# A change to a kernel

A Trainium2 kernel in raw Bass. Each change is traced through the code before it is run; then its result is given, and at the end why.

## The inputs

From the reference program:

~~~python
D_MODEL = 1024
BATCH = 1
SEQ = 1024
DEPTH = 1
GRID_W = 64
CTX_LEN = 256
N_FOURIER_GROUPS = 4
FOURIER_GROUP_W = 128
FOURIER_W = N_FOURIER_GROUPS * FOURIER_GROUP_W
N_HEADS = 8
QK_NOPE = 64
QK_ROPE = 32
HEAD_QK = QK_NOPE + QK_ROPE
V_DIM = 64
Q_LORA = 256
KV_LORA = 128
MLA_W = N_HEADS * V_DIM
N_BRANCH = 2
D_FF = 4 * D_MODEL
D_IN = FOURIER_W + Q_LORA + KV_LORA + QK_ROPE + N_BRANCH * D_MODEL
ROPE_THETA = 10000.0
Q_BLOCK = 128
EPS = 1e-6
DEPTH_2 = 2
N_MEM = 256
D_MAIN = D_MODEL
N_POOL_GROUPS = 4
POOL_WINDOWS = (2, 4, 8, 16)
POOL_GROUP = D_MAIN // N_POOL_GROUPS
FOX_HEADS = 16
FOX_HEAD_DIM = D_MAIN // FOX_HEADS
MEM_HEADS = 4
MEM_HEAD_DIM = 128
D_MEM = MEM_HEADS * MEM_HEAD_DIM
D_MIX = D_MAIN + D_MEM
D_IN_2 = 2 * D_MIX
N_A = DEPTH_2 // 2
N_B = DEPTH_2 - N_A
ALPHA = (2 * DEPTH_2) ** 0.25
BETA = (8 * DEPTH_2) ** -0.25
LN_EPS = 1e-5
_drawn_inputs = setup_inputs
def setup_inputs(seed=0):
    out = dict(first_inputs(seed))
    for name, value in second_inputs(seed + 1).items():
        if name != "x":
            out[name + "_2"] = value
    return out
def setup_inputs(seed=0):
    import zlib
    import numpy as np
    out = dict(_drawn_inputs(seed))
    spreads = {}
    factors = {'ctx': 8.0,
     'c_ctx': 6.529,
     'norm1_g': 7.826,
     'b_gate': 8.0,
     'q_norm_g': 8.0,
     'w_qb': 3.868,
     'kv_norm_g': 8.0,
     'q_gain': 8.0,
     'k_gain': 8.0,
     'mem_2': 3.037,
     'w_mem_kv_2': 2.868,
     'pool_scale_2': 3.3}
    for name, (base, spread) in spreads.items():
        noise = np.random.default_rng([zlib.crc32(name.encode()), seed]).standard_normal(out[name].shape)
        drawn = base * np.exp(spread * noise) if base else spread * noise
        out[name] = __import__('jax').numpy.asarray(drawn.astype(out[name].dtype))
    for name, factor in factors.items():
        out[name] = (out[name] * factor).astype(out[name].dtype)
    return out
~~~

## The kernel

This version passes the check below. Parts that the changes do not touch are left out, as marked.

~~~python
import math
from contextlib import ExitStack
import concourse.bass as bass
import numpy as np
from concourse import mybir
ALU = mybir.AluOpType
ACT = mybir.ActivationFunctionType
AXX = mybir.AxisListType.X
F = mybir.dt.float32
R = mybir.dt.float32r
P = 128
T = 1024
CTX = 256
KEYS = T + CTX
D = 1024
KT = D // P
HALF = 512
PW = 1024
NH, NOPE, ROPE, VD = 8, 64, 32, 64
# ... lines 20 to 24 left out
FOX = 16
# ... lines 26 to 63 left out
def projections(h):
    i = h // 2
    if h == FOX - 1:
# ... lines 67 to 133 left out
def build(nc, d, out, upto=99, dbg=None):
    ctx = ExitStack()
    with ctx:
# ... lines 137 to 155 left out
        rs = sb("rs", [P, KEYS])
        rs0 = nc.sbuf_base - 4 * KEYS
# ... lines 158 to 161 left out
        krate, krows = small("krate", 40, [P, NH, 10]), small("krows", 120, [P, P])
        acc = sb("acc", [P, KEYS])
        accr = nc.alloc_sbuf_tensor_at("accr", [P, T], R, offset=nc.sbuf_base - 4 * KEYS)
        tmp, mrow, tmpr = [], [], []
        for i in range(2):
            tmp.append(sb(f"tmp{i}", [P, KEYS]))
            tmpr.append(nc.alloc_sbuf_tensor_at(f"tmpr{i}", [P, T], R, offset=nc.sbuf_base - 4 * KEYS))
            mrow.append(nc.alloc_sbuf_tensor_at(f"mrow{i}", [P, P], R, offset=nc.sbuf_base - 4 * CTX))
# ... lines 170 to 179 left out
        Mhi, Mlo = at("Mhi", 0, [P, KT, CTX], R), at("Mlo", 8, [P, KT, CTX], R)
        Mraw = at("Mraw", 16, [P, KT, CTX])
        Mw = [[at(f"Mw{i}{n}", (24, 32, 56)[i] + 4 * n, [P, PW], R) for n in range(2)] for i in range(3)]
        mks = [at("mks_hi", 40, [P, MH, CTX], R), at("mks_lo", 44, [P, MH, CTX], R)]
        mvs = [at("mvs_hi", 48, [P, 2, HALF], R), at("mvs_lo", 52, [P, 2, HALF], R)]
        XT = at("XT", 64, [P, KT, T])
        CT = at("CT", 96, [P, KT, CTX])
        HChi, HClo = at("HChi", 104, [P, KT, CTX], R), at("HClo", 112, [P, KT, CTX], R)
        adaE = [at(f"adaE{i}", (0, 16, 104, 138)[i], [P, 2, KT, 256]) for i in range(4)]
        adas = [at(f"adas{i}", 122 + 8 * i, [P, KT, 256]) for i in range(2)]
        erow = [rs[0:2, HALF * b:HALF * b + HALF] for b in range(2)]
        acc2 = at("acc2", 138, [P, 4096])
        ql, kvl, kr = at("ql", 64, [P, 2, T]), at("kvl", 72, [P, KEYS]), at("kr", 77, [P, KEYS])
        Fhi, Flo = at("Fhi", 90, [P, KT, FW], R), at("Flo", 106, [P, KT, FW], R)
        qnhi, qnlo = at("qnhi", 122, [P, 2, T], R), at("qnlo", 130, [P, 2, T], R)
        kvhi, kvlo = at("kvhi", 138, [P, KEYS], R), at("kvlo", 143, [P, KEYS], R)
# ... lines 196 to 199 left out
        krs = [at("kr_hi", 64, [P, KEYS], R), at("kr_lo", 69, [P, KEYS], R)]
        stg = [[at(f"stg{j}{n}", (64, 74)[j] + 4 * n, [P, T], R) for n in range(2)] for j in range(2)]
        vst = [at(f"vst{j}", (64, 74)[j], [P, NH, 2, P], R) for j in range(2)]
# ... lines 203 to 211 left out
        Ea = [[at(f"Ea{j}{n}", 64 + 20 * j + 10 * n, [P, 10, CTX], R) for n in range(2)] for j in range(2)]
        Va = [at(f"Va{j}", 104 + 5 * j, [P, 10, P], R) for j in range(2)]
        keyB = [(acc[:, 0:T], acc[:, T:KEYS]), (rs[:, 0:T], at("keyB1", 158, [P, CTX])[:, :])]
        qrate = at("qrate", 159, [P, KT, NH])
        o32 = [at(f"o32{j}", 114 + 4 * j, [P, T]) for j in range(2)]
        At = [at("At_hi", 0, [P, NG, T], R), at("At_lo", 16, [P, NG, T], R)]
        sg = [[rs[:, 0:T], acc[:, 0:T]], [at(f"sg{j}", 64 + 4 * j, [P, T])[:, :] for j in range(2)]]
# ... lines 219 to 224 left out
        pu = [rs[:, 0:T + 16], acc[:, 0:T + 16]]
# ... lines 226 to 230 left out
        Km = [[at(f"Km{j}{n}", 44 - 4 * j + n, [P, CTX], R) for n in range(2)] for j in range(2)]
# ... lines 232 to 237 left out
        SGm = rs[:, 0:T]
        maskc = tmp[1][:, KEYS - P:KEYS]
# ... lines 240 to 244 left out
        ET = [[at("ETa_hi", 36, [P, 6, CTX], R), at("ETa_lo", 42, [P, 6, CTX], R)],
              [at("ETb_hi", 80, [P, KT, CTX], R), at("ETb_lo", 88, [P, KT, CTX], R)]]
        other = tmp[0][:, T:KEYS]
        SG = (rs, acc)
# ... lines 249 to 255 left out
        ps = ctx.enter_context(nc.psum_tensor("ps", [P, 8 * HALF], F))
# ... lines 257 to 259 left out
        mk_d = scratch("mk_d", 2, 2, P, MH, CTX)
# ... lines 261 to 263 left out
        kn_d, kr_d = scratch("kn_d", 2, 4, P, KEYS), scratch("kr_d", 2, ROPE, KEYS)
        rate_d = scratch("rate_d", NH, KEYS)
        v_d = scratch("v_d", P, NH, 10, P)
        cum_d = scratch("cum_d", FOX, T)
# ... lines 268 to 270 left out
        def S(name):
            if name not in sems:
                sems[name] = ctx.enter_context(nc.semaphore(name))
            return sems[name]
# ... lines 275 to 279 left out
            if isinstance(i, int):
                t, i = t + tiles * i, 0
            n = T0[stage] + t
            eng.wait_ge(g_free[n % 2], n // 2 + 1 + (tiles // 2) * i + PRIMED["g_free"])
        def pair_of(stage, t):
            n = T0[stage] + t
            return G[n % 2], g_free[n % 2]
        def panels_done(eng, stage, per, i, j):
            eng.wait_ge(S("panel_done"), P0[stage] + per * i + j + 1)
        def pair(pe, stage, tiles, i, t):
            if isinstance(i, int):
                t, i = t + tiles * i, 0
            n = T0[stage] + t
            pe.wait_ge(g_free[n % 2], n // 2 + (tiles // 2) * i + PRIMED["g_free"])
            return G[n % 2]
        def whi_of(w, k):
            return w[:, k * HALF:(k + 1) * HALF]
        def wout_weights(kind, x):
            return (whi[x % 2], wlo[x % 2]) if kind == "w" else Mw[x % 3]
        def dft_weights(n):
            return (whi[n // 2 % 2], wlo[n // 2 % 2]) if WAVES[n] == "C" else Sw[n // 2 % 2]
        def pm_buf(g, t):
            return pa[1]
        def pool_count(g, t, s):
            return g * (g + 1) + t * (g + 1) + s + 1
        PRIMED = {"mk_stored": 1, "mv_stored": 1, "y_lo": 1, "n2_acc": 1, "g_free": 1}
        PV = ps[:, 4 * HALF:6 * HALF]
        def mm3(o, wh, wl, xh, xl, start, stop):
            nc.tensor.matmul(o, wh, xh, start=start, stop=False)
            nc.tensor.matmul(o, wh, xl, start=False, stop=False)
            return nc.tensor.matmul(o, wl, xh, start=False, stop=stop)
        def others(r0):
            return slice(64 - r0, 128 - r0)
        SLOTS = 8 * NH
        LAST_QUERIES = (slice(0, 768), slice(768, T))
        def keys_of(g):
# ... lines 316 to 321 stand in the diff
            return ORDER.index(stage) <= upto
        def sp_program(sp):
            def load_panel(stage, per, i, j):
                if isinstance(i, int):
                    j, i = j + per * i, 0
                n = P0[stage] + LEAD + j
                q = n + per * i
                sp.wait_ge(S("split"), q - 1)
                for to, of in placed(raw[n % 2], q) if isinstance(i, int) else [(raw[n % 2][:, :], d["w"][q + STREAM_GAP])]:
                    sp.dma_start(to, of).then_inc(S(f"loaded{n % 2}"), 16)
            def stream(q):
                if q < P0["gates"]:
                    return 16 + q
                if q >= P0["mlp"]:
                    return STREAM_GAP + q
                if q < P0["wout"]:
                    return 16 + STREAM_GAP + q
                kind, t = WOUT[q - P0["wout"]]
                return t if kind == "m" else 16 + STREAM_GAP + P0["wout"] + t
            def placed(buf, q):
                if P0["dft"] <= q < P0["merge"]:
                    n = q - P0["dft"]
                    return [(buf[:, :], d["w"][DFT_AT + n // 2 + (4 if WAVES[n] == "S" else 0)])]
                if P0["merge"] <= q < P0["wout"]:
                    t = q - P0["merge"]
                    return [(buf[:, 0:HALF], wf_d[t].rearrange("p b c -> p (b c)")),
                            (buf[:, HALF:PW], d["w"][16 + STREAM_GAP + q][:, HALF:PW])]
                p0 = P0["gates"]
                if q < p0:
                    return [(buf[:, :], d["w"][stream(q)])]
                g0 = 16 + p0
                if q < P0["dft"]:
                    heads = d["w"][g0:g0 + 32:4].rearrange("h p c -> p h c")
                    if q == p0 + 2:
                        return [(buf[:, HALF * k:HALF * k + HALF].rearrange("p (h c) -> p h c", c=NOPE), heads[:, :, QK * k:QK * k + NOPE]) for k in range(2)]
                    if q == p0 + 3:
# ... lines 358 to 384 left out
                h = [kq_panel(h) for h in range(FOX)].index(m)
# ... lines 386 to 421 left out
            if on("gates"):
# ... lines 423 to 437 left out
                def store_prep(n):
# ... lines 439 to 445 left out
                    for m in range(2):
                        if kind == "kctx":
                            sp.dma_start(kn_d[m].rearrange("i p c -> p i c")[:, :, T:KEYS], f32(stg[j][m][:, :]).rearrange("p (i c) -> p i c", c=CTX)).then_inc(done, 16)
# ... lines 449 to 464 left out
                for t in range(16):
# ... lines 466 to 489 left out
                    if t == 13:
                        sp.wait_ge(S("rates"), 9)
                        sp.dma_start(rate_d.rearrange("h (t p) -> (h t) p", p=P), krows[0:NH * 10, :]).then_inc(S("rate_stored"), 16)
            if on("mla"):
# ... lines 494 to 501 left out
                def head_rates(h):
                    for b, c in zip(keyB[h % 2], (slice(0, T), slice(T, KEYS))):
# ... lines 504 to 536 left out
            if on("mla"):
                for h in range(NH - 2):
# ... lines 539 to 542 left out
                    sp.wait_ge(S("ml_out"), 12 * (h + 1) - 2)
                    head_v(h + 2)
            if on("merge"):
                sp.wait_ge(S("gate_stored"), 16 * 16)
                for t in range(8):
                    if t == 0:
                        sp.wait_ge(S("ml_x"), maxima_ahead(SLOTS))
                    if t == 1:
                        sp.wait_ge(S("ml_out"), 12 * NH - 2)
# ... lines 552 to 612 left out
            if on("forget"):
# ... lines 614 to 621 left out
                sp.dma_start(cum_d, ncum[0:FOX, :]).then_inc(S("cum_stored"), 16)
# ... lines 623 to 627 left out
            if on("fox"):
# ... lines 629 to 641 left out
                for h in range(FOX):
                    if h + 1 < FOX:
# ... lines 644 to 646 left out
                    elif h + 1 < FOX:
                        load_panel("fox", 25, 0, gate_panel(h // 2 + 1))
                    if h + 1 < FOX:
# ... lines 650 to 653 left out
                sp.wait_ge(S("fx_out"), 3 * (4 * (FOX - 1) + 2) + 1)
# ... lines 655 to 666 left out
        def pool_program(gp):
            def twice(n):
                two = [P0["gates"] + 2, P0["gates"] + 3] + list(range(P0["merge"], P0["wout"])) + [P0["fox"] + kq_panel(h) for h in range(FOX)]
# ... lines 670 to 756 left out
        def pe_program(pe):
# ... lines 758 to 836 left out
            square_columns(KT, KEYS // P)
            for _ in lat0:
                pass
            norm_rows("n1c", rlat[:, KT:KEYS // P], 2, 6)
            if on("lat"):
                for t in range(1, 4):
# ... lines 843 to 845 left out
                    else:
# ... lines 847 to 850 left out
                        o = ps[:, (2 + t) * HALF:(2 + t) * HALF + CTX]
                        done(blocks(o, wh, wl, HChi, HClo, range(KT), True, True, w=CTX))
# ... lines 853 to 868 left out
            if on("gates"):
# ... lines 870 to 884 left out
                def latent_sums():
# ... lines 886 to 888 left out
                    for t in range(KEYS // P):
                        last = nc.tensor.matmul(ps[:, 5 * HALF + t:5 * HALF + t + 1], tmp[1][:, t * P:t * P + P], onesf[:, 0:1], start=True, stop=True)
                        if t == KEYS // P - 1:
# ... lines 892 to 896 left out
                    for t in range(KEYS // P):
                        last = nc.tensor.matmul(ps[:, c0 + 18 + t:c0 + 19 + t], tmp[0][NOPE:QK, t * P:t * P + P], onesf[NOPE:QK, 0:1], start=True, stop=True)
                        if t == KEYS // P - 1:
# ... lines 900 to 916 left out
                def head_tile(n):
# ... lines 918 to 928 left out
                    for c in range(2):
# ... lines 930 to 939 left out
                        elif kind == "kctx":
                            for i in range(2):
                                w = slice(P * (2 * c + i), P * (2 * c + i) + P)
                                last = mm3(o[:, CTX * i:CTX * i + CTX], KV[0][:, w], KV[1][:, w], kvhi[:, T:KEYS], kvlo[:, T:KEYS], True, True)
# ... lines 944 to 947 left out
                def square_sums(n):
# ... lines 949 to 953 left out
                    for c in range(4 if kind == "kctx" else 2):
                        if kind == "kctx":
                            row, o, cs = 16 + 2 * c, ps[0:HEAD_ROWS, 6 * HALF:6 * HALF + CTX], slice(CTX * c, CTX * c + CTX)
# ... lines 957 to 970 left out
                norm_rows("latkv", rlat, KEYS // P, 4)
# ... lines 972 to 974 left out
                for n in range(len(PREP)):
                    if n == 13:
                        pe.wait_ge(S("rates"), 7)
                        nc.tensor.transpose(ps[0:NH * 10, 6 * HALF:6 * HALF + P], krate[:, :, :].rearrange("p h t -> p (h t)"), ident[:, :]).then_inc(S("rates"), 1)
# ... lines 979 to 1036 left out
            if on("mla"):
                pe.wait_ge(S("consts"), 32)
                def scores(t):
# ... lines 1040 to 1047 left out
                    for c0, c1, o in ((0, HALF, 2 * (t % 2)), (HALF, T, 2 * (t % 2) + 1), (T, KEYS, 4)):
# ... lines 1049 to 1052 left out
                        if c0 == T and t:
                            pe.wait_ge(S("ml_x"), context_read(t - 1))
                            if t >= 4:
                                pe.wait_ge(S("ml_out"), 3 * ((t - 4) // 2) + 3)
# ... lines 1057 to 1068 left out
                def values(u):
# ... lines 1070 to 1073 left out
                    pe.wait_ge(S("ml_x"), context_read(min(2 * u + 3, SLOTS - 1)))
                    o = ps[:, 4 * HALF + CTX:5 * HALF]
# ... lines 1076 to 1078 left out
                    last.then_inc(S("ml_out"), 1)
# ... lines 1080 to 1087 left out
                for t in range(SLOTS):
# ... lines 1089 to 1095 left out
                flips(SLOTS - 1)
                inverse_rows(NH - 1, SLOTS, 0)
                values(4 * NH - 1)
            if on("merge"):
# ... lines 1100 to 1125 left out
                pe.wait_ge(S("ml_x"), maxima_ahead(SLOTS))
                attention_part(0, range(3))
                pe.wait_ge(S("ml_inv"), 3 * NH + 1)
# ... lines 1129 to 1133 left out
            if on("wout"):
# ... lines 1135 to 1137 left out
                def memory_keys(j, l, hd):
# ... lines 1139 to 1142 left out
                    done(blocks(ps[:, b:b + CTX], wh, wl, Mhi, Mlo, range(KT), True, True, w=CTX))
# ... lines 1144 to 1210 left out
            def mem_tiles(l):
                st = f"mem{l + 1}"
                for t in range(7):
                    wh, wl = panel(st, 7, 0, t)
                    o = pair(pe, st, 7, 0, t)
                    if t == 0:
                        for x in range(2):
                            if l and x == 0:
                                pe.wait_ge(S("fx_x"), CHUNKS * FOX - 2)
                            elif l:
                                pe.wait_ge(S("fx_inv"), 3 * FOX)
# ... lines 1222 to 1234 left out
            def mem_heads(l, tiles, begun):
# ... lines 1236 to 1244 left out
                def scores(u):
# ... lines 1246 to 1251 left out
                    for q in range(2):
                        c = slice(P * (2 * p + q), P * (2 * p + q) + P)
                        last = mm3(ps[:, 4 * HALF + CTX * q:4 * HALF + CTX * q + CTX], Qm[h % 2][0][:, c], Qm[h % 2][1][:, c],
                                   Km[h % 2][0][:, :], Km[h % 2][1][:, :], True, True)
                    last.then_inc(S("mem_s"), 1)
                def flips(u):
# ... lines 1258 to 1260 left out
                    for kt in range(2):
                        for q in range(2):
                            c = 6 * HALF + CTX * kt + P * q
                            last = nc.tensor.transpose(ps[:, c:c + P], Em[u % 2][:, q, P * kt:P * kt + P], ident[:, :])
                    last.then_inc(S("mem_t"), 1)
                def values(u):
# ... lines 1267 to 1270 left out
                    o = ps[:, 7 * HALF + CTX * (u % 2):7 * HALF + CTX * (u % 2) + CTX]
# ... lines 1272 to 1292 left out
            def out_proj(l):
# ... lines 1294 to 1349 left out
                for n, (b, col_) in enumerate(((6, mean), (4, var))):
                    pe.wait_ge(S("ln_col"), 4 * l + (1, 4)[n])
                    for t in range(KT):
                        c = b * HALF + P * t
                        last = nc.tensor.matmul(ps[:, c:c + P], col_[:, t:t + 1].to_broadcast([P, P]), ident[:, :], start=True, stop=True)
# ... lines 1355 to 1388 left out
            if on("fox"):
                def half_free(m, s):
# ... lines 1391 to 1397 left out
                    h = [kq_panel(h) for h in range(FOX)].index(m - 1)
# ... lines 1399 to 1452 left out
                def values(h, p):
# ... lines 1454 to 1456 left out
                    if p == 0:
                        pe.wait_ge(S(f"head_v{h % 2}"), 8 * NH + 16 * (h // 2) + 16)
                    if h or p:
                        pe.wait_ge(S("fx_out"), 3 * (4 * h + p))
                    for kt in range(n + 1):
                        c0 = P if kt == n else 0
                        for x in range(2):
                            last = nc.tensor.matmul(ps[:, 5 * HALF + c0:5 * HALF + CTX], Vx[h % 2][:, kt, :], E[x][:, kt, c0:CTX],
# ... lines 1465 to 1479 left out
                for h in range(FOX):
                    steps = half_tiles(h)
                    share = FILL if h < FOX - 2 else FILL_LAST
# ... lines 1483 to 1493 left out
                    if h == FOX - 1:
# ... lines 1495 to 1498 left out
                    if h == FOX - 1:
# ... lines 1500 to 1545 left out
        def act_program(act):
            def copy(dst, src, sem, func=ACT.Copy, **kw):
                nc.scalar.activation(dst, src, func, **kw).then_inc(sem, 1)
# ... lines 1549 to 1566 left out
            def context_squares(a):
                for k in (a, a + 1):
                    if k >= 2:
                        act.wait_ge(S("sq_acc"), 8 + k - 1)
                    copy(tmp[k % 2][:, T:KEYS], CT[:, k, :], S("sq"), ACT.Square)
# ... lines 1572 to 1582 left out
            root(act, "n1c", rlat[:, KT:KEYS // P])
            apply_act(act, "n1c", KT, CTX, lambda k: HChi[:, k, :], lambda k: scc[:, k:k + 1], lambda k: modc[:, k:k + 1], c0=T)
            if on("lat"):
                for t in range(4):
# ... lines 1587 to 1590 left out
                    else:
                        r, dst = ((slice(0, P), kvl), (slice(64, QK), kr))[t - 2]
                        copy(dst[r, 0:T], g[r, :], free)
                        copy(dst[r, T:KEYS], ps[r, (2 + t) * HALF:(2 + t) * HALF + CTX], S("lat_ctx"))
# ... lines 1595 to 1612 left out
            if on("gates"):
# ... lines 1614 to 1665 left out
                for n in range(len(PREP)):
# ... lines 1667 to 1678 left out
                    if n == 13:
                        act.wait_ge(S("rates"), 8)
                        copy(krows[0:NH * 10, :], ps[0:NH * 10, 6 * HALF:6 * HALF + P], S("rates"))
                    head_tile(n)
                for t in range(tiles_by(len(PREP) - 1), 16):
                    gate(t)
            if on("dft"):
                for t in range(KT):
                    act.wait_ge(S("dft_s"), t + 1)
                    copy(Phi[:, t, :], ps[:, P_BANK[t] * HALF:(P_BANK[t] + 1) * HALF], S("dft_hi"))
                act.wait_ge(S("wf_moved"), STAGED + 64)
                copy(W64[0:96, :], w64, S("dft_hi"))
                panels_done(act, "dft", 8, 0, 6)
                for b in range(2):
                    copy(Y1[0][:, b, :], ps[:, (4 + b) * HALF:(5 + b) * HALF], S("dft_hi"))
                copy(row, ps[0:1, 7 * HALF:8 * HALF], S("dft_hi"))
                act.wait_ge(S("dft_lo"), made_low("ze"))
                for r in (0, 32):
                    copy(E64[r:r + 4, 0:HALF], ps[0:4, 6 * HALF:7 * HALF], S("dft_hi"))
                panels_done(act, "dft", 8, 0, 7)
                for b in range(2):
                    copy(Y2[0][:, b, :], ps[:, (2 + b) * HALF:(3 + b) * HALF], S("dft_hi"))
                act.wait_ge(S("dft_s"), 9)
                copy(Y1c[:, :, 0:1], ps[:, 7 * HALF:7 * HALF + 2].rearrange("p (b x) -> p b x", x=1), S("dft_hi"))
                for r in (0, 32):
                    copy(E64[r:r + 4, HALF:HALF + 1], ps[0:4, 7 * HALF + 2:7 * HALF + 3], S("dft_hi"))
            if on("mla"):
                act.wait_ge(S("wf_moved"), STAGED + 96)
                act.wait_ge(S("consts"), 32)
                copy(identr[:, :], ident[:, :], S("identr"))
                copy(onesr[:, :], onesf[:, :], S("identr"))
                def flip_hi(t):
                    u = t // 2
                    if u >= 2:
                        act.wait_ge(S("ml_out"), 3 * (u - 2) + 1)
                    for g in range(3):
                        k = keys_of(g)
                        act.wait_ge(S("ml_t"), 3 * t + g + 1)
                        copy(Ea[u % 2][0][:, k[0]:k[-1] + 1, P * (t % 2):P * (t % 2) + P],
# ... lines 1718 to 1729 stand in the diff
                    copy(At[0][:, i, :], o32[i % 2][:, :], S("ml_at"))
                def last_pair_hi():
                    for n, c in enumerate(LAST_QUERIES):
                        act.wait_ge(S("ml_inv"), 3 * NH + n)
                        copy(At[0][:, 3, c], o32[1][:, c], S("ml_at"))
                for t in range(SLOTS):
                    if t:
                        flip_hi(t - 1)
                    exps(t)
                    if t >= 3 and t % 2:
                        other_half((t - 3) // 2)
                    if t >= 16 and t % 16 == 4:
                        pair_hi(t // 16 - 1)
                flip_hi(SLOTS - 1)
                other_half(4 * NH - 1)
                last_pair_hi()
            if on("merge"):
                act.wait_ge(S("ml_at"), 10)
                for t in range(9):
                    if t < 8:
                        act.wait_ge(S("dft_s"), t + 10)
                        if t >= 2:
                            act.wait_ge(S("y_full"), t - 1)
                        copy(p2c[t % 2][:, :], pair_of("merge", 2 * t)[0][:, HALF:T], S("dft_hi"))
                    if t:
                        act.wait_ge(S("y_full"), t)
                        copy(Yhi[:, t - 1, :], mmA[1 - t % 2][:, :], S("y_hi"))
            if on("wout"):
                def memory_keys(l, hd):
                    panels_done(act, "wout", 24, 0, WOUT.index(("m", 8 * l + hd)))
                    if hd == 0:
                        act.wait_ge(S("mk_stored"), 32 * l + PRIMED["mk_stored"])
                    b = (6 + hd % 2) * HALF
                    copy(mks[0][:, hd, :], ps[:, b:b + CTX], S("mk_hi"))
                def memory_values(l):
                    panels_done(act, "wout", 24, 0, WOUT.index(("m", 8 * l + 7)))
# ... lines 1766 to 1826 left out
            def mem_heads(l):
# ... lines 1828 to 1831 left out
                def exps(u):
# ... lines 1833 to 1836 left out
                    for q in range(2):
                        x = 8 * (h % 2) + 2 * p + q
                        copy(Em[u % 2][:, q, :], ps[:, 4 * HALF + CTX * q:4 * HALF + CTX * q + CTX], S("mem_exp"), ACT.Exp, scale=SCALE["mem"],
# ... lines 1840 to 1887 left out
            def out_proj(l):
# ... lines 1889 to 1892 left out
                copy(rs[:, 0:T], ps[:, 4 * HALF:6 * HALF], S("ln_sh"), scale=1.0 / P)
# ... lines 1894 to 1911 left out
                if l == 0:
# ... lines 1913 to 1915 left out
                    copy(rs[:, 0:T], ps[:, 4 * HALF:6 * HALF], S("ln_sh"))
# ... lines 1917 to 1927 left out
            if on("forget"):
                r = slice(0, FOX)
# ... lines 1930 to 1948 left out
            if on("fox"):
# ... lines 1950 to 1969 left out
                    else:
                        act.wait_ge(S("cum"), 1)
                        if x >= 2:
                            act.wait_ge(S("fx_yg"), x - 1)
                        copy(SG[x % 2][:, c], g, S("fx_sig"), ACT.Tanh, scale=0.5)
                def exps(h, qt):
                    x = 8 * (h % 2) + qt
                    act.wait_ge(S("fx_x"), CHUNKS * h + first_chunk(qt) + chunks_of(qt))
                    e = tmp[qt % 2][:, 0:P * qt + P]
                    copy(e, e, S("fx_e"), ACT.Exp, scale=-1.0, bias=neg_max[:, x:x + 1], accum_out=row_sum[:, x:x + 1])
                def flip_hi(h, qt):
                    p = qt // 2
                    if 4 * h + p >= 2:
                        act.wait_ge(S("fx_out"), 3 * (4 * h + p) - 5)
                    for x in range(chunks_of(qt)):
                        n = CHUNKS * h + first_chunk(qt) + x
                        k0, k1 = 4 * x, min(4 * x + 4, qt + 1)
                        act.wait_ge(S("fx_t"), n + 1)
                        b = (3 + n % 2) * HALF
                        copy(ET[p % 2][0][:, k0:k1, P * (qt % 2):P * (qt % 2) + P], ps[:, b:b + P * (k1 - k0)].rearrange("p (k q) -> p k q", q=P), S("fx_hi"))
                def other_half(h, p):
                    o = others(64 * (h % 2))
                    r = slice(64 * (h % 2), 64 * (h % 2) + 64)
                    act.wait_ge(S("fx_out"), 3 * (4 * h + p) + 1)
                    copy(other[r, :], ps[o, 5 * HALF:5 * HALF + CTX], S("fx_out"))
                for x in (("kq", 0, 0), ("kq", 0, 1), ("gate", 0, 0), ("gate", 0, 1)):
                    project(*x)
                for h in range(FOX):
                    before = projections(h - 1)[2:] if h else []
                    mine = projections(h)[0:2]
                    for qt in range(8):
                        if qt:
                            flip_hi(h, qt - 1)
                        exps(h, qt)
                        if qt in (3, 5, 7):
                            other_half(h, qt // 2 - 1)
# ... lines 2006 to 2012 stand in the diff
            if on("mem2"):
                mem_heads(1)
            if on("out2"):
                out_proj(1)
        def dve_program(dve):
            def sub(lo, x, hi, sem):
                nc.vector.tensor_tensor(lo, x, f32(hi), ALU.subtract).then_inc(sem, 1)
            def tt(o, a, b, op, sem):
                nc.vector.tensor_tensor(o, a, b, op).then_inc(sem, 1)
            nc.vector.memset(onesf[:, :], 1.0).then_inc(S("memsets"), 1)
            c = 0
            for name, places in PRIMED.items():
                for sem in ([S(name)] if name != "g_free" else [S(f"{name}{b}") for b in range(2)]):
                    for _ in range(places):
                        nc.vector.memset(primes[:, c:c + 1], 0.0).then_inc(sem, 1)
                        c += 1
            dve.wait_ge(S("silu"), 1)
            pairs = lambda x: x.rearrange("p (x k) -> p k x", x=2)
            tt(silc[:, :].rearrange("p (k x) -> p k x", x=2), pairs(cols[:, 0:16]), pairs(sigc[:, :]), ALU.mult, S("silu"))
            dve.wait_ge(S("silu"), 2)
            def ada(c, dst, sil0, sem, wait_self):
                for k in range(KT):
                    o = dst
                    w_ = adas[c % 2][:, k, :]
                    s_ = silc[:, 2 * k + sil0:2 * k + sil0 + 1]
                    if k == 0:
                        ins = nc.vector.tensor_scalar(o, w_, s_, None, ALU.mult)
                    else:
                        dve.wait_ge(S("ada_link"), wait_self(k))
                        ins = nc.vector.scalar_tensor_tensor(o, w_, s_, o, ALU.mult, ALU.add)
                    ins.then_inc(S("ada_link") if k < KT - 1 else S(sem), 1)
            dve.wait_ge(S("x_loaded"), 16)
            for k in range(KT):
                dve.wait_ge(S("sq"), k + 1)
                if k == 0:
                    nc.vector.tensor_copy(acc[:, 0:T], tmp[0][:, 0:T]).then_inc(S("sq_acc"), 1)
# ... lines 2049 to 2051 left out
            def context_squares(a):
                for k in (a, a + 1):
                    dve.wait_ge(S("sq"), 8 + k + 1)
                    if k == 0:
                        nc.vector.tensor_copy(acc[:, T:KEYS], tmp[0][:, T:KEYS]).then_inc(S("sq_acc"), 1)
                    else:
                        dve.wait_ge(S("sq_acc"), 8 + k)
                        tt(acc[:, T:KEYS], acc[:, T:KEYS], tmp[k % 2][:, T:KEYS], ALU.add, S("sq_acc"))
# ... lines 2060 to 2082 left out
            mean_square(dve, "n1c", rlat[:, KT:KEYS // P], ps[:, m6 + KT:m6 + KEYS // P], D)
            dve.wait_ge(S("norm_rows"), 2)
            apply_dve(dve, "n1c", KT, lambda k: CT[:, k, :], CTX, lambda k: HClo[:, k, :], lambda k: HChi[:, k, :], ps[:, 6 * HALF:6 * HALF + CTX], c0=T)
            if on("f"):
# ... lines 2087 to 2117 left out
                tt(kvl[:, :], kvl[:, :], ps[:, 4 * HALF:4 * HALF + KEYS], ALU.mult, S("lat_rows_read"))
# ... lines 2119 to 2137 left out
            if on("gates"):
# ... lines 2139 to 2164 left out
                def rates():
# ... lines 2166 to 2168 left out
                    tt(qrate[:, :, :], sums[:, :, 0:NH], lat_ms[:, :, :].to_broadcast([P, KT, NH]), ALU.add, S("rates"))
                    for a, b, c in ((0, KT, NH), (KT, 10, 2 * NH)):
                        nc.vector.scalar_tensor_tensor(krate[:, :, a:b], sums[:, 0:b - a, c:c + NH].rearrange("p t h -> p h t"), 1.0 / QK,
                                                       kr_ms[:, :, a:b].to_broadcast([P, NH, b - a]), ALU.mult, ALU.add).then_inc(S("rates"), 1)
# ... lines 2173 to 2193 left out
                        nc.vector.memset(f32(E64[0:96, :]), 0.0).then_inc(S("dft_lo"), 1)
                dve.wait_ge(S("dft_hi"), made_high("w64"))
                sub(W64[32:64, :], tmp[0][32:64, 0:T], W64[32:64, :], S("dft_lo"))
                dve.wait_ge(S("dft_lo"), made_low("m2"))
                flat = lambda x: x[:, :, :, :].rearrange("p t b c -> p (t b c)")
                dve.wait_ge(S("wf_moved"), STAGED + 64)
                nc.vector.scalar_tensor_tensor(flat(Wm), flat(Wa), keep, flat(Wb), ALU.mult, ALU.subtract).then_inc(S("dft_lo"), 1)
                dve.wait_ge(S("dft_lo"), made_low("wm"))
                tt(flat(Wa), flat(Wa), flat(Wb), ALU.add, S("dft_lo"))
                for b in range(2):
                    dve.wait_ge(S("dft_hi"), made_high(f"y1{b}"))
                    sub(Y1[1][:, b, :], ps[:, (4 + b) * HALF:(5 + b) * HALF], Y1[0][:, b, :], S("dft_lo"))
                dve.wait_ge(S("dft_hi"), made_high("e1"))
                sub(E64[64:68, 0:HALF], ps[0:4, 6 * HALF:7 * HALF], E64[0:4, 0:HALF], S("dft_lo"))
                for b in range(2):
                    dve.wait_ge(S("dft_hi"), made_high(f"y2{b}"))
                    sub(Y2[1][:, b, :], ps[:, (2 + b) * HALF:(3 + b) * HALF], Y2[0][:, b, :], S("dft_lo"))
                dve.wait_ge(S("dft_hi"), made_high("ce1"))
                sub(Y1c[:, :, 1:2], ps[:, 7 * HALF:7 * HALF + 2].rearrange("p (b x) -> p b x", x=1), Y1c[:, :, 0:1], S("dft_lo"))
                sub(E64[64:68, HALF:HALF + 1], ps[0:4, 7 * HALF + 2:7 * HALF + 3], E64[0:4, HALF:HALF + 1], S("dft_lo"))
            if on("mla"):
                def row_max(t):
                    h, qt = t // 8, t % 8
                    col_ = neg_max[:, 8 * (h % 2) + qt:8 * (h % 2) + qt + 1]
                    x0 = maxima_ahead(t)
                    parts = ((T, KEYS, 4, 3), (0, T, 2, 2)) if t % 2 else ((0, HALF, 0, 1), (HALF, T, 1, 2), (T, KEYS, 4, 3))
                    if t >= 2:
                        dve.wait_ge(S("ml_t"), 3 * (t - 1))
                    if qt == 0:
                        dve.wait_ge(S(f"ml_qk{h % 2}"), 128 * (h // 2) + 160)
                    top = mx[:, 16 + qt:17 + qt]
                    for n, (c0, c1, o, made) in enumerate(parts):
                        dve.wait_ge(S("ml_s"), 3 * t + made)
                        if n:
                            dve.wait_ge(S("ml_x"), x0 + n)
                        rate = keyB[h % 2][1] if c0 == T else keyB[h % 2][0][:, c0:c1]
# ... lines 2230 to 2236 stand in the diff
                        k = keys_of(g)
                        c = slice(P * (t % 2), P * (t % 2) + P)
                        dve.wait_ge(S("ml_hi"), 3 * t + g + 1)
                        sub(Ea[u % 2][1][:, k[0]:k[-1] + 1, c], ps[:, (5 + g) * HALF:(5 + g) * HALF + P * len(k)].rearrange("p (k q) -> p k q", q=P),
                            Ea[u % 2][0][:, k[0]:k[-1] + 1, c], S("ml_lo"))
# ... lines 2242 to 2249 stand in the diff
                    nc.vector.reciprocal(inv_sum[:, x], row_sum[:, x]).then_inc(S("ml_inv"), 1)
# ... lines 2251 to 2257 stand in the diff
                    dve.wait_ge(S("ml_at"), 2 * i + 1)
                    sub(At[1][:, i, :], o32[i % 2][:, :], At[0][:, i, :], S("ml_at"))
                def last_product(n):
                    c = LAST_QUERIES[n]
# ... lines 2262 to 2268 stand in the diff
                        dve.wait_ge(S("ml_at"), 8)
# ... lines 2270 to 2287 stand in the diff
                last_pair_lo()
            if on("merge"):
                def fourier_part(t):
                    f, free = pair_of("merge", 2 * t)
                    m, c = mmA[t % 2], 7 * HALF + 2 * t
                    dve.wait_ge(S("dft_s"), t + 10)
                    nc.vector.tensor_reduce(m[:, HALF:HALF + 1], ps[:, c:c + 2], AXX, ALU.add).then_inc(S("dft_lo"), 1)
                    dve.wait_ge(S("dft_hi"), made_high(f"f{t}"))
                    tt(m[:, 0:HALF], f[:, 0:HALF], p2c[t % 2][:, :], ALU.add, S("dft_lo"))
                    tt(m[:, T - 1:HALF:-1], f[:, 1:HALF], p2c[t % 2][:, 1:HALF], ALU.subtract, free)
                def low_part(t):
                    dve.wait_ge(S("y_hi"), t + 1)
                    sub(Ylo[:, t, :], mmA[t % 2][:, :], Yhi[:, t, :], S("y_lo"))
                for t in range(8):
                    m = mmA[t % 2]
                    fourier_part(t)
                    if t:
                        low_part(t - 1)
                    dve.wait_ge(S(f"sg_loaded{t % 2}"), 32 * (t // 2) + 32)
                    evicted(dve, "merge", 16, 0, 2 * t)
                    dve.wait_ge(S("dft_lo"), made_low(f"s{t}"))
                    tt(m[:, :], m[:, :], sg[t % 2][0], ALU.mult, S("dft_lo"))
                    panels_done(dve, "merge", 8, 0, t)
                    g, free = pair_of("merge", 2 * t + 1)
                    if t:
                        dve.wait_ge(S("y_full"), t)
                    tt(mm2[:, :], g, sg[t % 2][1], ALU.mult, free)
                    evicted(dve, "merge", 16, 0, 2 * t + 1)
                    dve.wait_ge(S("dft_lo"), made_low(f"g{t}"))
                    tt(m[:, :], m[:, :], mm2[:, :], ALU.add, S("y_full"))
                low_part(7)
            if on("wout"):
                def memory_keys(l, hd):
                    dve.wait_ge(S("mk_hi"), 4 * l + hd + 1)
                    b = (6 + hd % 2) * HALF
                    sub(mks[1][:, hd, :], ps[:, b:b + CTX], mks[0][:, hd, :], S("mk_lo"))
# ... lines 2324 to 2427 left out
            def mem_heads(l):
                st = f"mem{l + 1}"
                n0, h0 = PAIRS * l, 8 * l
                def row_max(u):
                    h, p = divmod(u, 4)
                    x = 8 * (h % 2) + 2 * p
                    top = mx[:, 16 + 2 * (u % 2):18 + 2 * (u % 2)]
                    dve.wait_ge(S("mem_s"), n0 + u + 1)
                    nc.vector.reduce_max(top, ps[:, 4 * HALF:5 * HALF].rearrange("p (q k) -> p q k", q=2), AXX).then_inc(S("mem_max"), 1)
                    dve.wait_ge(S("mem_max"), 2 * (n0 + u) + 1)
                    nc.vector.tensor_scalar(neg_max[:, x:x + 2], top, -SCALE["mem"], None, ALU.mult).then_inc(S("mem_max"), 1)
# ... lines 2439 to 2486 left out
            def out_proj(l):
                st = f"out{l + 1}"
                nc.vector.memset(ln_eps, LN_EPS).then_inc(S("memsets"), 1)
                s_row = rs[:, 0:T]
# ... lines 2491 to 2571 left out
                def scaled(k):
# ... lines 2573 to 2575 left out
                    tt(tmp[k % 2][:, 0:T] if l == 0 else Z[:, k, :], Z[:, k, :], rs[:, 0:T] if l == 0 else ps[:, 4 * HALF:6 * HALF], ALU.mult, S("ap_t"))
# ... lines 2577 to 2601 left out
            if on("forget"):
                r = slice(0, FOX)
# ... lines 2604 to 2614 left out
                nc.vector.memset(rs[r, 0:T], 1.0).then_inc(S("gate_log"), 1)
# ... lines 2616 to 2620 left out
                nc.vector.tensor_tensor_scan(ncum[r, :], rs[r, 0:T], acc[r, 0:T], 0.0, ALU.mult, ALU.add).then_inc(S("cum"), 1)
                token_values(1)
            if on("fox"):
# ... lines 2624 to 2641 left out
                def row_max(h, qt, x):
                    col_ = neg_max[:, 8 * (h % 2) + qt:8 * (h % 2) + qt + 1]
# ... lines 2644 to 2650 left out
                        dve.wait_ge(S("fx_x"), n)
                    c0, c1 = HALF * x, min(HALF * x + HALF, (qt + 1) * P)
                    b = (n % 3) * HALF
                    nc.vector.tensor_tensor_reduce(tmp[qt % 2][:, c0:c1], ps[:, b:b + c1 - c0], ncB[:, c0:c1], -1.0, col_ if x else 3e38, ALU.add,
                                                   ALU.min, col_).then_inc(S("fx_x"), 1)
                def flip_lo(h, qt, x):
                    p = qt // 2
                    n = CHUNKS * h + first_chunk(qt) + x
                    k0, k1 = 4 * x, min(4 * x + 4, qt + 1)
                    dve.wait_ge(S("fx_hi"), n + 1)
                    b = (3 + n % 2) * HALF
                    c = slice(P * (qt % 2), P * (qt % 2) + P)
                    sub(ET[p % 2][1][:, k0:k1, c], ps[:, b:b + P * (k1 - k0)].rearrange("p (k q) -> p k q", q=P), ET[p % 2][0][:, k0:k1, c], S("fx_lo"))
                def add(h, p):
                    r = slice(64 * (h % 2), 64 * (h % 2) + 64)
                    dve.wait_ge(S("fx_out"), 3 * (4 * h + p) + 2)
                    if h == 0 and p == 0:
                        dve.wait_ge(S("fx_vst"), 32)
                    tt(Y32[r, h // 2, CTX * p:CTX * p + CTX], ps[r, 5 * HALF:5 * HALF + CTX], other[r, :], ALU.add, S("fx_out"))
                def gate(i):
                    dve.wait_ge(S("fx_inv"), 3 * (2 * i + 2))
                    dve.wait_ge(S("fx_g"), 2 * i + 2)
                    nc.vector.scalar_tensor_tensor(Y32[:, i, :], Y32[:, i, :], 0.5, SG[i % 2][:, 0:T], ALU.mult, ALU.mult).then_inc(S("fx_yg"), 1)
                for x in (("kq", 0, 0), ("kq", 0, 1), ("gate", 0, 0), ("gate", 0, 1)):
                    project(*x)
                for h in range(FOX):
                    r = slice(64 * (h % 2), 64 * (h % 2) + 64)
                    before = projections(h - 1)[2:] if h else []
                    mine = projections(h)[0:2]
                    for qt in range(8):
                        for x in range(chunks_of(qt)):
                            row_max(h, qt, x)
                        for x in range(chunks_of(qt - 1) if qt else 0):
                            flip_lo(h, qt - 1, x)
                        if qt in (3, 5, 7):
                            add(h, qt // 2 - 1)
# ... lines 2687 to 2695 stand in the diff
                    nc.vector.reciprocal(inv_sum[:, x], row_sum[:, x]).then_inc(S("fx_inv"), 1)
                    for x in range(2):
                        flip_lo(h, 7, x)
                    add(h, 3)
                    dve.wait_ge(S("fx_inv"), 3 * h + 2)
                    dve.wait_ge(S("fx_out"), 3 * (4 * h + 4))
                    tt(Y32[r, h // 2, :], Y32[r, h // 2, :], ps[r, HALF:HALF + T], ALU.mult, S("fx_inv"))
                gate(7)
            if on("mem2"):
                mem_heads(1)
            if on("out2"):
                out_proj(1)
        @block.sync
        def _(sp):
            sp_program(sp)
        @block.gpsimd
        def _(gp):
            pool_program(gp)
        @block.tensor
        def _(pe):
            pe_program(pe)
        @block.scalar
        def _(act):
            act_program(act)
        @block.vector
        def _(dve):
            dve_program(dve)
def _tiles(w):
    k, n = w.shape
    return w.reshape(k // P, P, n // P, P).transpose(2, 1, 0, 3).reshape(n // P, P, k)
def _moving(w):
    k, n = w.shape
    return w.reshape(k // 256, 2, P, n).transpose(0, 2, 1, 3).reshape(k // 256, P, 2 * n)
def _padded(a):
    return np.pad(a, ((0, 0), (0, 0), (0, PW - a.shape[2])))
def _feature_major(x):
    n = x.shape[0]
    return np.ascontiguousarray(x.T.reshape(KT, P, n).transpose(1, 0, 2))
def _stream(i):
# ... lines 2735 to 2740 left out
    for h in range(NH):
        q = qb[:, QK * h:QK * h + QK].reshape(2, P, QK).transpose(1, 0, 2).reshape(1, P, 2 * QK)
        parts += [_padded(q), gates[2 * h:2 * h + 1], _padded(kvb[None, :, P * h:P * h + P]), gates[2 * h + 1:2 * h + 2]]
    parts.append(_padded(kvb.reshape(P, NH, P)[:, :, NOPE:].reshape(1, P, FW)))
# ... lines 2745 to 2764 left out
    fg = np.pad(w_kv2[:, 2 * D:], ((0, 0), (0, P - FOX)))
# ... lines 2766 to 2780 left out
def _rope():
# ... lines 2782 to 2786 left out
    cos, sin = np.ones((QK, KEYS), np.float32), np.zeros((QK, KEYS), np.float32)
# ... lines 2788 to 2816 left out
~~~

## The check

Each version is built for the chip and then run in the instruction-level simulator with its race detector on. The run must end, and the outputs must be finite and agree with the reference within bounds. A version can fail by a data race, a semaphore race, a deadlock, NaN or inf, wrong values, a read of memory that it has not written, or a refusal by the build. The simulator fills memory that was never written with NaN and refuses most reads of bytes that still belong to an earlier tile.

## Change 1, to the kernel above

~~~diff
--- before.py
+++ after.py
@@ -316,6 +316,10 @@
             return range(4 * g, min(4 * g + 4, 10))
         def context_read(t):
             return maxima_ahead(t) + (1 if t % 2 else 3)
+        def sums_ahead(t):
+            return max(0, (t + 1) // 2 - 2)
+        def summed(u):
+            return 3 * u + 6 if 2 * u + 4 < SLOTS else SLOTS + u + 1
         def maxima_ahead(t):
             return 5 * (t // 2) + 3 * (t % 2)
         def on(stage):
@@ -1718,12 +1722,13 @@
                              ps[:, (5 + g) * HALF:(5 + g) * HALF + P * len(k)].rearrange("p (k q) -> p k q", q=P), S("ml_hi"))
                 def exps(t):
                     x = 8 * (t // 8 % 2) + t % 8
-                    act.wait_ge(S("ml_max"), t + 1)
+                    act.wait_ge(S("ml_made"), t + 1 + sums_ahead(t))
                     copy(tmp[t % 2][:, :], tmp[t % 2][:, :], S("ml_e"), ACT.Exp, bias=neg_max[:, x:x + 1], accum_out=row_sum[:, x:x + 1])
                 def other_half(u):
                     h = u // 4
                     r = slice(64 * (h % 2), 64 * (h % 2) + 64)
                     act.wait_ge(S("ml_out"), 3 * u + 1)
+                    copy(o32[h // 2 % 2][r, CTX * (u % 4):CTX * (u % 4) + CTX], ps[r, 4 * HALF + CTX:5 * HALF], S("ml_out"))
                     copy(rs[r, T:KEYS], ps[others(64 * (h % 2)), 4 * HALF + CTX:5 * HALF], S("ml_out"))
                 def pair_hi(i):
                     act.wait_ge(S("ml_inv"), 6 * i + 6)
@@ -2006,7 +2011,7 @@
                         if qt == 0:
                             for x in before:
                                 project(*x)
-                        if qt in (2, 4 if h < FOX - 2 else 5) and mine:
+                        if qt in (2, 5) and mine:
                             project(*mine[qt // 4])
                     flip_hi(h, 7)
                     other_half(h, 3)
@@ -2230,7 +2235,7 @@
                         nc.vector.tensor_tensor_reduce(tmp[t % 2][:, c0:c1], ps[:, o * HALF:o * HALF + c1 - c0], rate, qrate[:, qt, h:h + 1],
                                                        top if n else -3e38, ALU.mult, ALU.max, top).then_inc(S("ml_x"), 1)
                     dve.wait_ge(S("ml_x"), x0 + len(parts))
-                    nc.vector.tensor_scalar(col_, top, -1.0, None, ALU.mult).then_inc(S("ml_max"), 1)
+                    nc.vector.tensor_scalar(col_, top, -1.0, None, ALU.mult).then_inc(S("ml_made"), 1)
                 def flip_lo(t):
                     u = t // 2
                     for g in range(3):
@@ -2242,8 +2247,9 @@
                 def add(u):
                     h, p = u // 4, u % 4
                     r = slice(64 * (h % 2), 64 * (h % 2) + 64)
-                    dve.wait_ge(S("ml_out"), 3 * u + 2)
-                    tt(o32[h // 2 % 2][r, CTX * p:CTX * p + CTX], ps[r, 4 * HALF + CTX:5 * HALF], rs[r, T:KEYS], ALU.add, S("ml_out"))
+                    dve.wait_ge(S("ml_out"), 3 * u + 3)
+                    o = o32[h // 2 % 2][r, CTX * p:CTX * p + CTX]
+                    tt(o, o, rs[r, T:KEYS], ALU.add, S("ml_made"))
                 def inverse(h):
                     x = slice(8 * (h % 2), 8 * (h % 2) + 8)
                     dve.wait_ge(S("ml_e"), 8 * h + 8)
@@ -2251,7 +2257,7 @@
                 def product(h, b):
                     r = slice(64 * (h % 2), 64 * (h % 2) + 64)
                     dve.wait_ge(S("ml_inv"), 3 * h + 2)
-                    dve.wait_ge(S("ml_out"), 12 * h + 12)
+                    dve.wait_ge(S("ml_made"), summed(4 * h + 3))
                     o = o32[h // 2 % 2][r, :]
                     tt(o, o, ps[r, b * HALF:b * HALF + T], ALU.mult, S("ml_inv"))
                 def pair_lo(i):
@@ -2262,7 +2268,7 @@
                     r = slice(64, 128)
                     if n == 0:
                         dve.wait_ge(S("ml_inv"), 3 * NH - 1)
-                    dve.wait_ge(S("ml_out"), 12 * NH - 3 + 3 * n)
+                    dve.wait_ge(S("ml_made"), summed(4 * NH - 2 + n))
                     tt(o32[1][r, c], o32[1][r, c], ps[r, c], ALU.mult, S("ml_inv"))
                 def last_pair_lo():
                     for n, c in enumerate(LAST_QUERIES):
@@ -2270,18 +2276,19 @@
                         sub(At[1][:, 3, c], o32[1][:, c], At[0][:, 3, c], S("ml_at"))
                 for t in range(SLOTS):
                     row_max(t)
+                    if t >= 4 and t % 2 == 0:
+                        add(t // 2 - 2)
                     if t >= 8 and t % 8 == 3:
                         product(t // 8 - 1, 0)
                     if t:
                         flip_lo(t - 1)
-                    if t >= 3 and t % 2:
-                        add((t - 3) // 2)
                     if t >= 8 and t % 8 == 1:
                         inverse(t // 8 - 1)
                     if t >= 16 and t % 16 == 4:
                         pair_lo(t // 16 - 1)
                 inverse(NH - 1)
                 flip_lo(SLOTS - 1)
+                add(4 * NH - 2)
                 last_product(0)
                 add(4 * NH - 1)
                 last_product(1)
@@ -2687,9 +2694,9 @@
                         if qt == 0:
                             for x in before:
                                 project(*x)
-                        if qt in (2, 4 if h < FOX - 2 else 5) and mine:
+                        if qt in (2, 5) and mine:
                             project(*mine[qt // 4])
-                        if qt == 3 and h % 2 == 0 and h:
+                        if qt == 1 and h % 2 == 0 and h:
                             gate(h // 2 - 1)
                     x = slice(8 * (h % 2), 8 * (h % 2) + 8)
                     dve.wait_ge(S("fx_e"), 8 * h + 8)
~~~

### Trace

1. The hunks in order.
 a. Adds `sums_ahead` and `summed`, two index formulas.
 b. `exps` (ACT) waits on `ml_made` instead of `ml_max`. `other_half` gains a copy of `ps[r, 4 * HALF + CTX:5 * HALF]` (bank 4) into `o32`, incrementing `ml_out`.
 c. ACT in fox: the second own projection is always at `qt == 5`.
 d. `row_max` increments `ml_made`.
 e. `add` waits for `ml_out` 3u+3, adds `o32` and `rs[r, T:KEYS]` in SBUF, and increments `ml_made`.
 f. `product` and `last_product` wait on `ml_made` at `summed(...)`.
 g. DVE loop: `add(t // 2 - 2)` at even t >= 4, and `add(4 * NH - 2)` after the last `flip_lo`.
 h. DVE in fox: projection at 5, `gate` at `qt == 1`.

2. Do the counts of `ml_made` agree? DVE alone increments it, and the Trainium skill's PSUM page states that VectorE queues are strict FIFO. Before `row_max(t)` completes, adds were issued at even t' with 4 <= t' < t. For t=4 that is none, and `sums_ahead(4)` = 0. For t=5 it is one, and 3-2 = 1. For t=6 it is one (3-2), and for t=7 two. For t=63 it is 30 (t' = 4..62), and 32-2 = 30. The wait at t=63 is 94 = 64+30. These agree.

3. `summed(u)`: `add(0)` follows `row_max(4)`, giving 5+1 = 6 = 3*0+6. `add(29)` follows `row_max(62)`: 63+30 = 93 = 87+6. `add(30)` comes after all 64 maxima: 64+31 = 95. `add(31)`: 96. `product(h,0)` runs at t=8h+11 and needs `add(4h+3)`, issued at t=8h+10, so its wait can be met. `last_product(0)` waits 95, `last_product(1)` 96; each follows its add.

4. `ml_out`: per u, PE `values(u)` gives 3u+1 and the two ACT copies give 3u+2 and 3u+3. The printed SP wait `12 * (h + 1) - 2` = 3(4h+3)+1 still names a `values`. The total stays 96. Whether an omitted line still names `ml_max` cannot be seen.

5. Can bank 4 collide? ACT now reads it twice, while DVE reads its first half in `row_max`. `values(u)` waits `context_read(min(2 * u + 3, SLOTS - 1))`, so the maxima through slot 2u+3 have left bank 4. The next PE write there, `scores(2u+4)`, waits `ml_out` 3*((t-4)//2)+3 = 3u+3, which is the second ACT copy. `row_max(2u+4)` can read its context only after that. The two readers stay apart and the matmul waits for both copies. For u=31 there is no later context read in this stage.

6. Are the operands legal? The copies go PSUM to SBUF on ACT. The first keeps the rows r; the second is the old shifted one. The add has two SBUF inputs, `o32[r]` and `rs[r]`, both starting at partition 0 or both at 64, hence the same quadrant, so the VectorE page's hang condition does not arise. All are F. `o32` is read after 3u+3, so both copies have landed.

7. Reuse of `o32` across pairs: pair i first writes at u=8i, in `other_half` at ACT slot 16i+3. The last DVE reader of the same buffer is `pair_lo(i-2)` at t=16i-12. `exps(16i+3)`, just before on ACT, waits for a much later DVE count. For the first write, `values(0)` follows the earlier PE reads of the Flo region, and `exps(3)` follows DVE's earlier work. Products touch rows of completed heads. Closed.

8. Reuse of `rs[r, T:KEYS]` is the delicate one: a single buffer, written by ACT in `other_half(u)` and read by DVE in `add(u)`. Formerly the count 3u was the completion of `add(u-1)`; now it is the second ACT copy. Does anything still put `add(u-1)` before `other_half(u)`?
 - u=1: `add(0)` is at t=4. `other_half(1)` follows `exps(5)`, which waits 6+1 = 7. That count includes `add(0)`, at 6. Ordered.
 - u=15: `other_half` follows `exps(33)`, waiting 34+15 = 49. `add(14)` reaches 42+6 = 48. Ordered.
 - u=30: it follows `exps(63)`, waiting 94. `add(29)` reaches 93. Ordered.

9. The tail, u=31. ACT runs `flip_hi(SLOTS - 1)` and then `other_half(4 * NH - 1)`, with no further `exps`. Its only wait is `ml_out` >= 94, from `values(31)`. DVE runs `row_max(63)`, `flip_lo(62)`, `inverse(7)`, `flip_lo(63)`, and only then `add(30)`. Both u=30 and u=31 have h=7, so r = 64:128 in each. `add(30)` reads `rs[64:128, T:KEYS]`; the second copy of `other_half(31)` overwrites exactly those bytes.

10. Does `values(31)` carry the order? Its printed wait is `context_read(63)`, a `row_max(63)` increment issued before `add(30)`. It also needs the high and low flips of slot 63, whose last DVE part is `flip_lo(63)`, again before `add(30)`. The count 93 now comes from the ACT copy of `other_half(30)`. `add(30)` signals only `ml_made` 95, a new name that no unchanged PE line can wait on, and the printed `other_half` does not wait on it. Only a wait for `ml_inv` after `last_product(0)` could stand in; the printed PE line for that count is in merge, after `values(31)`. Lines 1070 to 1073 and 1080 to 1087 are left out, so such a wait there is not excluded.

11. In time, `add(30)` would normally run while the long `values(31)` matmul chain proceeds, so the numbers may come out right. That is timing, not an order. `flip_lo(63)` can release PE, PE releases ACT, and `add(30)` stands outside that chain. The read and the write are unordered.

12. The other new access in the tail: the first copy of `other_half(31)` writes `o32[1][64:128, 768:1024]`, while `add(30)` has columns 512:768 and `last_product(0)` 0:768. Disjoint.

13. Fox: `mine[5 // 4]` is `mine[1]`, as before, and ACT and DVE move alike. `gate(h//2-1)` at `qt == 1` needs `fx_inv` 3h, reached at the end of head h-1 on DVE. `fx_g` h belongs to the previous pair; `before` is finished at qt 0. An earlier `gate` releases `fx_yg` sooner. The PE interleaving is in omitted lines; heads 14 and 15 already used 5. Nothing printed shows a cycle.

14. Weighing: counters, bank 4 and operand rules hold, and every `rs` reuse is ordered by the `exps` wait except the last. There, moving `add(30)` behind the loop while `ml_out` 93 became an ACT increment leaves a write-after-read on `rs[64:128, 1024:1280]` with no printed edge. The forecast is that the race detector reports it, before any wrong value would be seen; a hidden wait is the remaining route to a pass.

Verdict before the run: it fails with a data race (chance of passing: 10 in 100).

### Result

The version failed with a data race.

~~~text
RaceCondition: Single-core race (core 0)
WRITE(rs) without proper synchronization with prior op READ(rs) which is DVE instruction #921, but this WRITE is only synchronized with DVE instructions through #920.
Prior Instruction I-22627 : DVE TensorTensor wait:S[ml_out]>=93 out=[dt.float32@o321_148_set+66048:[[1024, 64], [1, 256]]] in=[dt.float32@o321_148_set+66048:[[1024, 64], [1, 256]], dt.float32@rs_set+82944:[[1280, 64], [1, 256]]] op=AluOpType.add  update:S[ml_made]++1
Current Instruction I-19004 : ACT Activation out=[dt.float32@rs_set+82944:[[1280, 64], [1, 256]]] in=[dt.float32@ps_set+2304:[[4096, 64], [1, 256]], 0, 1, 0] func=ActivationFunctionType.Copy  update:S[ml_out]++1
~~~

## Trying a fix

Step 9 found this fault. DVE #921, waiting for `ml_out` 93, is `add(30)` reading rs+82944 (partition 64, column 1024). The unsynchronized ACT write there, from ps+2304, is the shifted copy of `other_half(31)`. ACT must first see `ml_made` 95, which is `summed(30)`.

~~~diff
--- before.py
+++ after.py
@@ -1747,4 +1747,5 @@
                         pair_hi(t // 16 - 1)
                 flip_hi(SLOTS - 1)
+                act.wait_ge(S("ml_made"), summed(4 * NH - 2))
                 other_half(4 * NH - 1)
                 last_pair_hi()
~~~

`summed(30)` is 95, the count `add(30)` alone completes, so its read of `rs` precedes the last pair of copies. No cycle arises: `add(30)` needs `ml_out` 93 from `other_half(30)`, and `flip_lo(63)` needs only `flip_hi(63)`, both earlier on ACT. Count 96 follows those copies. Earlier pairs are ordered by `exps`. The remaining risk is a fault hidden behind this one, chiefly in the moved fox projections, whose PE order is left out. Chance of passing: 77 in 100.

The patched version passed the check.

The run confirms that the race is gone and no second fault shows in the simulator; the patched version was not run on a chip. The patch cures the fault. It also holds back the first copy of `other_half(31)`, whose `o32` columns are disjoint, and so gives up that overlap with `add(30)`. ACT "must first see" 95 is too strong: moving `add(4 * NH - 2)` before `flip_lo(SLOTS - 1)` would likely also do. The fox hunks were not tested alone.

## Why change 1 failed

A wait for a count orders only the instructions whose increments it includes, and whatever is ordered before those. That rests on the semaphore counts and on the Trainium skill's overview, which calls unsynchronised access by independent engines a real hazard. Before the change, `add(30)` itself gave `ml_out` 93, so the wait of `other_half(31)` for 94 included it. A chip could give wrong sums if `add(30)` ran late, though the usual timing would probably hide it (not run).

The trace in hindsight. Steps 8 to 10 decided it, and they hold. Recounted: `sums_ahead(63)` = 30, `summed(29)` = 93, `summed(30)` = 95, `context_read(63)` = 159, still before `add(30)`. The result settles step 10's doubt: no wait in the left-out PE lines puts `add(30)` before `other_half(31)`. Step 7's closing for the first `o32` writes rested on an unprinted order of PE reads of `Flo`, and step 13 on omitted interleaving. The patched version keeps both changes, so the check found no fault there.

To carry over. When a change moves an increment from one engine's instruction to another's under the same count, list every wait that relied on the old owner. Test the last trip separately, where the loop's substitute wait (here the one in `exps`) no longer follows.
